# A change to a kernel

A Trainium2 kernel in Tile. Each change is traced through the code before it is run; then its result is given, and at the end why.

## The inputs

From the reference program:

~~~python
D_MODEL = 1024
BATCH = 1
SEQ = 1024
DEPTH = 2
CTX_LEN = 256
GRID_W = 64
MIX_W = D_MODEL
FOURIER_W = MIX_W // 4
FOURIER_GROUPS = 4
FOURIER_GD = FOURIER_W // FOURIER_GROUPS
POOL_W = MIX_W // 4
POOL_WINDOWS = (2, 4, 8, 16)
POOL_GD = POOL_W // len(POOL_WINDOWS)
ATTN_W = MIX_W - FOURIER_W - POOL_W
QK_DIM = 64
V_DIM = 2 * QK_DIM
N_HEADS = ATTN_W // V_DIM
QK_W = N_HEADS * 2 * QK_DIM
Q_BLOCK = 128
ROPE_THETA = 10000.0
EPS = 1e-6
A_OFF = 0
B_OFF = A_OFF + FOURIER_W
Q_OFF = B_OFF + POOL_W
K_OFF = Q_OFF + QK_W
V_OFF = K_OFF + QK_W
G_OFF = V_OFF + ATTN_W
IN_W = G_OFF + MIX_W
DEPTH_2 = 1
CHUNK = 64
SUB = 16
N_SUB = CHUNK // SUB
A_HEADS = 8
A_DK = 128
A_KEY = A_HEADS * A_DK
A_DV = D_MODEL // A_HEADS
B_HEADS = 4
B_KEY = D_MODEL // 2
B_DK = B_KEY // B_HEADS
B_DV = D_MODEL // B_HEADS
B_RANK = 16
B_GATE_NORM = 16.0
C_HEADS = 8
C_DK = 128
C_KEY = C_HEADS * C_DK
C_DV = D_MODEL // C_HEADS
C_CONV = 4
C_QKV = 2 * C_KEY + D_MODEL
D_FF = 4 * D_MODEL
def setup_inputs(seed=0):
    out = dict(first_inputs(seed))
    for name, value in second_inputs(seed + 1).items():
        if name != "x":
            out[name + "_2"] = value
    return out
def setup_inputs(seed=0):
    import zlib
    import numpy as np
    out = dict(_drawn_inputs(seed))
    spreads = {}
    factors = {'qk_norm_g': 8.0, 'lam_vecs': 2.81, 'subln_g': 3.789}
    for name, (base, spread) in spreads.items():
        noise = np.random.default_rng([zlib.crc32(name.encode()), seed]).standard_normal(out[name].shape)
        drawn = base * np.exp(spread * noise) if base else spread * noise
        out[name] = jnp.asarray(drawn.astype(out[name].dtype))
    for name, factor in factors.items():
        out[name] = (out[name] * factor).astype(out[name].dtype)
    return out
~~~

## The kernel

This version passes the check below. Parts that the changes do not touch are left out, as marked.

~~~python
import math
from contextlib import ExitStack, nullcontext
import numpy as np
import concourse.bass as bass
import concourse.tile as tile
from concourse import mybir
F32 = mybir.dt.float32
F32R = mybir.dt.float32r
I32 = mybir.dt.int32
AF = mybir.ActivationFunctionType
ALU = mybir.AluOpType
AX = mybir.AxisListType
ADD, SUB, MUL, MAX, MIN = ALU.add, ALU.subtract, ALU.mult, ALU.max, ALU.min
D = 1024
KT = 8
TX = 1024
TC = 256
T = TX + TC
NTT = T // 128
SEG = ((0, 512), (512, 512), (1024, 256))
# ... lines 21 to 32 stand in the diff
def shape_tables():
    t = {}
    t["ident"] = np.eye(128, dtype=np.float32)
    rows = TX // 64
    row = np.repeat(np.arange(rows), 64).astype(np.float32)
    col = np.tile(np.arange(64), rows).astype(np.float32)
    inv = (np.float32(10000.0) ** (-np.arange(0, 32, 2, dtype=np.float32) / np.float32(32))).astype(np.float32)
# ... lines 40 to 45 left out
    for n, L in (("dft_x", TX), ("dft_c", TC)):
# ... lines 47 to 58 left out
    for tl in range(2):
        for g in range(2):
            w = (2, 4, 8, 16)[tl * 2 + g]
            lo, hi = w // 2, w - w // 2 - 1
            p = slice(g * 64, g * 64 + 64)
            inv_w[p, tl] = 1.0 / w
            for j in range(lo):
                edge[p, tl, j] = w / (j + hi + 1)
            for j in range(16 - hi, 16):
                edge[p, tl, j] = w / (16 - j + lo)
# ... lines 69 to 73 left out
    lv = [i == j] + [(i // m == j // m + 1) & (j // m % 2 == 0) for m in (1, 2, 4, 8, 16)]
    t["lvmask"] = np.tile(np.stack([m.T for m in lv], 1), (4, 1, 1)).astype(np.float32)
# ... lines 76 to 81 left out
    for n, L in enumerate((TX, TC)):
# ... lines 83 to 87 left out
LAG = 3
SOON, EARLY = 600, 2
AHEAD, NAHEAD = 100, 2
LATE = dict(w4=("yt", "ym", "mix", "xn"), w2=("sssq", "ssacc", "ntt", "xts"))
# ... lines 92 to 102 left out
class Model:
    def __init__(self, tc, a, out, ctx, dbg=None, stop=None):
        self.tc, self.nc, self.a, self.out, self.ctx = tc, tc.nc, a, out, ctx
# ... lines 106 to 109 left out
    def grid(self, name, shape, *counts):
        if not counts:
            return self.dr.tile(shape, F32, name=name)
        return [self.grid(f"{name}_{i}", shape, *counts[1:]) for i in range(counts[0])]
    def pool(self, name, bufs=1, space=None, ctx=None, side="left"):
        kw = {"space": space} if space is not None else {}
        if space != bass.MemoryType.DRAM:
            kw.update(side=side, reuse_waits="tile")
        return (ctx or self.ctx).enter_context(self.tc.tile_pool(name=name, bufs=bufs, **kw))
    def ring(self, pool, shape, dt, tag, n, name=None):
        i = self.turns[tag] = (self.turns.get(tag, -1) + 1) % n
        return (pool[i] if isinstance(pool, list) else pool).tile(shape, dt, tag=f"{tag}_{i}", name=name or tag, bufs=1)
    def rsqrt_ops(self, y, x, tmp):
        G = self.nc.gpsimd
        e = self.half.to_broadcast(list(x.shape)) if len(x.shape) == 2 else self.half.unsqueeze(1).to_broadcast(list(x.shape))
        return [lambda: G.tensor_tensor(out=y, in0=x, in1=e, op=ALU.pow),
                lambda: G.tensor_tensor(out=tmp, in0=y, in1=y, op=MUL),
                lambda: G.tensor_tensor(out=tmp, in0=tmp, in1=x, op=MUL),
                lambda: G.tensor_scalar(out=tmp, in0=tmp, scalar1=-0.5, scalar2=1.5, op0=MUL, op1=ADD),
                lambda: G.tensor_tensor(out=y, in0=tmp, in1=y, op=MUL)]
# ... lines 130 to 134 left out
    def split(self, srcs, piece=2):
        nc = self.nc
        out = []
        for blocks in srcs:
# ... lines 139 to 142 left out
            for ap in blocks:
                k, n = ap.shape[0] // 128, ap.shape[1]
                nc.sync.dma_start(out=raw[:, :k, o:o + n], in_=ap.rearrange("(k p) n -> p k n", p=128))
                o += n
            nc.scalar.activation(out=hi[:, :k, :o], in_=raw[:, :k, :o], func=AF.Copy)
# ... lines 148 to 150 left out
    def split_wide(self, ap):
# ... lines 152 to 155 left out
        nc.scalar.activation(out=hi, in_=raw, func=AF.Copy)
# ... lines 157 to 162 left out
        mm(ps, a[0], b[0], start=first, stop=False)
        mm(ps, a[0], b[1], start=False, stop=False)
        mm(ps, a[1], b[0], start=False, stop=last)
    def proj_fm(self, cols, h, segs, evac):
        w = self.load_w(*cols)
        n = sum(c.shape[1] for c in cols)
# ... lines 169 to 176 left out
    def proceed(self, stages=None):
# ... lines 178 to 182 left out
        if stages:
            self.late.append(stages)
    def proj_tm(self, cols, h, segs, evac):
        w = self.load_w(*cols)
        n = sum(c.shape[1] for c in cols)
# ... lines 188 to 195 left out
    def build(self):
        self.cp = self.pool("const")
        self.dr = self.pool("dram", space=bass.MemoryType.DRAM)
# ... lines 199 to 205 left out
    def setup(self):
# ... lines 207 to 211 left out
        self.half = self.ind[:, 4:5]
# ... lines 213 to 217 left out
    def vectors(self, rows, gi):
        nc, cp = self.nc, self.cp
        with ExitStack() as es:
            sp = self.pool("vload", ctx=es)
            tp = self.pool("vps", bufs=1, space=PSUM, ctx=es)
# ... lines 223 to 251 left out
    def block1(self):
# ... lines 253 to 260 left out
        self.x_d = [self.dr.tile([128, 8, T if i < 2 else TX], F32, name=f"x_d{i}") for i in range(3)]
        self.open_h(T)
        with ExitStack() as es:
# ... lines 264 to 267 left out
            mp = self.pool("modp", ctx=es, space=PSUM)
            sp = self.pool("xin", ctx=es)
            tp = self.pool("xps", space=PSUM, ctx=es)
# ... lines 271 to 292 left out
    def block1_constants(self, b1):
# ... lines 294 to 302 left out
        with ExitStack() as es:
            lp_ = self.pool("lam", ctx=es)
            lv = lp_.tile([128, 512], F32, name="lv")
# ... lines 306 to 351 left out
    def mod_stages(self, l, c0, sb, tp, bufs, add, tag="modps", depth=1):
        nc = self.nc
        V = nc.vector
# ... lines 355 to 386 left out
        V.tensor_tensor(out=m, in0=pt, in1=b.unsqueeze(2).to_broadcast([128, 4, 2]), op=ADD)
# ... lines 388 to 391 left out
    def norm_pools(self, es, depth=2, side="left", bps=1):
# ... lines 393 to 406 left out
        ps = self.npp.tile([128, 4, 2], F32, tag="st", name="st", bufs=1)
# ... lines 408 to 413 left out
    def bcast_all(self, rs, ln):
        bp = self.npp.tile([128, 512], F32, tag="bp", name="bp", bufs=self.bps)
# ... lines 416 to 419 left out
        self.nc.tensor.matmul(ps, col.to_broadcast([128, 128]), self.ident, start=True, stop=True)
    def norm_mod(self, l, xk, g, rs=None):
# ... lines 422 to 424 left out
        bp = self.rms_bcast(xk, ln) if rs is None else self.bcast_all(rs, ln)
# ... lines 426 to 438 left out
    def norm_gain(self, xk, gain, g):
        nc, h = self.nc, self.h[g]
        ln = SEG[g][1]
        bp = self.rms_bcast(xk, ln)
# ... lines 443 to 447 left out
    def layer(self, l):
# ... lines 449 to 469 left out
        with ExitStack() as es:
# ... lines 471 to 473 left out
            at = [ap.tile([128, T], F32, name=f"at{f}") for f in range(2)]
# ... lines 475 to 522 left out
            for t in range(NTT):
                v.append(vp.tile([128, 512], F32, tag=f"v_f{t}", name="v_f"))
# ... lines 525 to 578 left out
        V = nc.vector
# ... lines 580 to 583 left out
        st = sp.tile([128, 512], F32, tag="qst", name="qst", bufs=7)[:, :ln]
# ... lines 585 to 601 left out
        V.tensor_scalar(out=ms, in0=stp[:, :nt].rearrange("p t m -> p m t"), scalar1=EPS, scalar2=None, op0=ADD)
# ... lines 603 to 617 left out
        V.tensor_tensor(out=w, in0=st, in1=bc, op=MUL)
# ... lines 619 to 632 left out
    def attention(self, l, es, ak, ps_s, qk_d, v, g_d, y_d, upd):
        nc = self.nc
        V, G, mm = nc.vector, nc.gpsimd, nc.tensor.matmul
# ... lines 636 to 730 left out
        def at(i):
# ... lines 732 to 742 left out
        def step(i):
            new, nxt, dif, trn, done = at(i), at(i + 1), at(i - 1), at(i - LAG), odd(i - LAG - 3)
# ... lines 745 to 753 left out
            def ocopy():
                if done:
# ... lines 756 to 760 left out
                    if done.qt in (3, 7):
                        ends.append([i, key, done.qt])
# ... lines 763 to 768 left out
            def turn_hx():
                t = cx[2]
                if t:
                    if t.qt == 8:
                        t.parts.append(sp.tile([128, 2, 256], F32, tag="p_x", name="p_x", bufs=1))
                    o = t.qt % 2 * 128
                    nc.scalar.activation(out=t.parts[0][:, :, o:o + 128], in_=t.tps[0], func=AF.Copy)
# ... lines 776 to 780 left out
            def ocopy_x():
                if cp:
                    key = cp.hd, 2
                    chunk[key] = sp.tile([128, 256], F32, tag="oX", name="oX", bufs=1)
                    nc.scalar.activation(out=chunk[key], in_=cp.o_ps, func=AF.Copy)
                    ends.append([i + 6 - CTX[1], key, 9])
# ... lines 787 to 809 left out
            def square():
                for e, j, a in each():
                    if j == 0:
                        e.append(self.norm_square(*a, g_d))
            acts = dict(O=ocopy, S1=lambda: scores_m(new, 1), E0=lambda: exps(new, 0), M1=lambda: top(new, 1), k=tick,
# ... lines 815 to 817 left out
                        E1=lambda: exps(new, 1), S0=lambda: scores_m(nxt, 0), M0=lambda: top(nxt, 0),
                        T2=tlast, H2=lambda: turn_h(trn, 2), R=lambda: ratio(new), L2=llast, Q=square,
# ... lines 820 to 830 left out
    def norm_square(self, hd, t0, n, oT, sp, g_d):
# ... lines 832 to 836 left out
        nc.scalar.activation(out=sq[:, :ln], in_=oT[:, :ln], func=AF.Square)
# ... lines 838 to 842 left out
    def norm_rsqrt(self, hd, t0, n, oT, sp, s0, ps, chain):
        V = self.nc.vector
        ms, tmp, rs = (sp.tile([128, 4], F32, tag=f"o{k}", name=f"o{k}", bufs=2)[:, :n] for k in ("ms", "tm", "rs"))
        s = s0[:, t0:t0 + n]
        G = self.nc.gpsimd
        G.tensor_tensor(out=tmp, in0=s, in1=s, op=MUL)
        G.tensor_scalar(out=tmp, in0=tmp, scalar1=EPS, scalar2=None, op0=MUL)
        V.scalar_tensor_tensor(out=ms, in0=ps[:, 2, 0:2 * n:2], scalar=1.0 / 128, in1=tmp, op0=MUL, op1=ADD)
        chain += self.rsqrt_ops(rs, ms, tmp)
        return rs
    def norm_bcast(self, hd, t0, n, oT, sp, rs, ps, half):
        for j in range(2):
            self.bcast(ps[:, 2 + j], rs[:, 2 * half + j:2 * half + j + 1])
    def norm_apply(self, hd, t0, n, oT, sp, gain, ps, half, y_d):
        o = oT[:, 256 * half:256 * half + 256]
        self.nc.vector.scalar_tensor_tensor(out=o, in0=o, scalar=gain, in1=ps[:, 2:4].rearrange("p a b -> p (a b)"), op0=MUL, op1=MUL)
        if half < n // 2 - 1:
# ... lines 860 to 862 left out
    def fourier_pool(self, l, w_in, segs, sp, tp, g_d, y_d, at, wbd, wc, gate, then):
        nc, a = self.nc, self.a
        V, G = nc.vector, nc.gpsimd
        parts = [("dft_x", 0, TX, 6), ("dft_c", TX, TC, 8)][:2 if 2 in segs else 1]
# ... lines 867 to 870 left out
        def column(name):
            t = {}
            def evac(f, g, ps):
# ... lines 874 to 876 left out
                nc.scalar.activation(out=t[f][:, off:off + ln], in_=ps, func=AF.Copy)
# ... lines 878 to 885 left out
        for f in range(2):
# ... lines 887 to 889 left out
            for nm, off, L, ac in parts:
                H = L // 2
                x = at[f][:, off:off + L]
                eo = eo_[:, off:off + L].rearrange("p (j t) -> p j t", j=2)
                V.tensor_copy(out=eo[:, 0, 0:1], in_=x[:, 0:1])
                G.memset(eo[:, 1, 0:1], 0.0)
# ... lines 896 to 898 left out
                x2 = x.rearrange("p (t two) -> p two t", two=2)
# ... lines 900 to 906 left out
                for t in range(H // 128):
# ... lines 908 to 912 left out
                    nc.scalar.activation(out=uv[f, 0][:, i], in_=pv, func=AF.Copy)
                    V.tensor_tensor(out=uv[f, 1][:, i], in0=pv, in1=uv[f, 0][:, i].bitcast(F32), op=SUB)
        gate(0, then)
        y = at
        for nm, off, L, ac in parts:
# ... lines 918 to 929 left out
            for f in range(2):
                mw = mws[f, nm]
                e = sp.tile([128, 512], F32, tag="sg", name="fe", bufs=2)[:, :H]
                alt = self.ind[:, ac:ac + 2].unsqueeze(1).to_broadcast([128, H // 2, 2])
                V.scalar_tensor_tensor(out=e.rearrange("p (t two) -> p t two", two=2), in0=alt, scalar=mw[:, 0:1],
                                       in1=eps[f][:, :H].rearrange("p (t two) -> p t two", two=2), op0=MUL, op1=ADD)
# ... lines 936 to 939 left out
        for f in range(2):
            for g in segs:
                off, n = SEG[g]
                gated(f, off, n, lambda gt: G.tensor_tensor(out=gt, in0=y[f][:, off:off + n], in1=gt, op=MUL))
# ... lines 944 to 975 left out
    def block2(self):
        self.y2_d = self.grid("y2_d", [128, 2, TX], 2, 3)
# ... lines 978 to 984 left out
    def home(self, tag):
        if tag == "y":
            return self.hp
        return self.mp if tag in {RING.get(n, home) for home, names in LATE.items() for n in names} else self.mq
    def wt(self, name, shape=None, dt=F32):
        tag = RING.get(name, "w4")
        return self.home(tag).tile(shape or [128, TX], dt, tag=tag, name=name, bufs=BUFS[tag])
    def wh(self, name, shape=None, dt=F32):
        tag = RING.get(name, "w2")
        return self.home(tag).tile(shape or [128, 512], dt, tag=tag, name=name, bufs=BUFS[tag])
    def st(self, name, shape, dt=F32, bufs=4):
        return (self.mp if name in SMALL else self.mq).tile(shape, dt, tag=f"s_{name}", name=name, bufs=bufs)
    def mixer(self, es):
        nc, a, h = self.nc, self.a, self.h
        self.mp = self.pool("mx", ctx=es)
        mq_es = ExitStack()
# ... lines 1001 to 1007 stand in the diff
        self.g2_d = self.grid("g2_d", [128, 8, 128], 3, 8)
        self.W = W
        self.heads = [dict(y=[None, None], parts=set(), yt={}) for _ in range(4)]
        self.running = {}
        self.mo = {}
        self.np_, self.npp = self, self
# ... lines 1014 to 1017 left out
        end = 1 + max(i for i, n in enumerate(MIX_LAST.split()) if n not in LAST)
        for p, order in zip(range(4), (MIX, MIX, MIX, MIX_LAST)):
            for i, name in enumerate(order.split()):
                if p == 3 and i == end:
# ... lines 1022 to 1030 left out
    def mixer_constants(self, mp):
# ... lines 1032 to 1046 left out
        self.lb = mp.tile([128, 2, 8], F32, name="lb")
# ... lines 1048 to 1054 left out
        nc.vector.tensor_scalar(out=self.lb[:, 0], in0=pr, scalar1=0.0, scalar2=1.0, op0=MAX, op1=MIN)
        nc.vector.tensor_scalar(out=self.lb[:, 1], in0=self.lb[:, 0], scalar1=-1.0, scalar2=1.0, op0=MUL, op1=ADD)
        self.ab = ab
    def piece(self, kind, name, *args):
        key = (kind, name) + args
        if key not in self.running:
            of = getattr(self, kind + name.rstrip("01"))
            self.running[key] = of(*args, *(int(c) for c in name if c.isdigit()))
# ... lines 1063 to 1070 stand in the diff
        if p:
            return
        W, ab = self.W, self.ab
        wgk = self.wh("wgk")[0:16]
        nc.scalar.dma_start(out=wgk, in_=a["gla_w_gk_2"][0])
        sm = self.wt("sm")[0:32]
        w = self.load_w(W[:, 6144:6160], W[:, 10256:10272])
        for g in (0, 1):
# ... lines 1079 to 1081 left out
            nc.scalar.activation(out=sm[:, 512 * g:512 * g + 512], in_=ps[:32], func=AF.Copy)
        self.delta_scalars(ab, sm)
        self.f_d = self.grid("f_d", [128, TX], 4)
        z, e = ([self.wt(n) for _ in range(4)] for n in ("bz", "be"))
        for p in range(4):
            bias = self.vec["gla_b_gk_2"][:, p:p + 1]
            for off in (0, 512):
                ps = self.tpp.tile([128, 512], F32, tag="tp", name="gkp")
                nc.tensor.matmul(ps, wgk[:, 128 * p:128 * p + 128], sm[0:16, off:off + 512], start=True, stop=True)
                nc.vector.tensor_scalar(out=z[p][:, off:off + 512], in0=ps, scalar1=bias, scalar2=None, op0=ADD)
            nc.scalar.activation(out=e[p], in_=z[p], func=AF.Abs)
            nc.scalar.activation(out=e[p], in_=e[p], func=AF.Exp, scale=-1.0)
        for p in range(4):
            nc.scalar.activation(out=e[p], in_=e[p], func=AF.Ln, bias=1.0)
            nc.vector.scalar_tensor_tensor(out=z[p], in0=z[p], scalar=0.0, in1=e[p], op0=MIN, op1=SUB)
        for p in range(4):
            nc.scalar.activation(out=z[p], in_=z[p], func=AF.Exp, scale=1.0 / 16)
# ... lines 1099 to 1105 left out
    def gates(self, p, g0, br, f):
# ... lines 1107 to 1111 left out
        for tt in range(4):
# ... lines 1113 to 1118 left out
            sg = self.wh("gs", [128, 2, 256])
# ... lines 1120 to 1123 left out
            nc.gpsimd.tensor_tensor(out=t, in0=t, in1=gain.unsqueeze(1).to_broadcast([128, 2, 128]), op=MUL)
# ... lines 1125 to 1131 left out
    def out_norm(self, o, p, f0, br, eps, dv):
        nc = self.nc
        V = nc.vector
        n = len(o)
        h = self.heads[p]
        new = h["y"][f0] is None
        if new:
            for i in range(n):
                h["y"][f0 + i] = self.wt(f"y{f0 + i}", [128, 8, 128])
        for cs in (slice(0, 4), slice(4, 8)) if p == 3 and br == 2 else (slice(0, 8),):
            nt = cs.stop - cs.start
            gt = []
            for i in range(n):
                t = self.wt("gt", [128, 8, 128])[:, cs] if nt == 8 else self.wh("gth", [128, 4, 128])
                nc.sync.dma_start(out=t, in_=self.g2_d[br][2 * p + f0 + i][:, cs])
                gt.append(t)
            ss = [self.st("on_ss", [128, 8])[:, :nt] for _ in o]
            ms, rs, tmp = (self.st(f"on_{k}", [128, 8])[:, :nt] for k in ("ms", "rs", "tmp"))
            for i, ot in enumerate(o):
                for c in range(nt):
                    junk = self.st("on_j", [128, 128], bufs=2)
                    nc.scalar.activation(out=junk, in_=ot[:, cs.start + c], func=AF.Square, accum_out=ss[i][:, c:c + 1])
            if n == 2:
                V.tensor_tensor(out=ss[0], in0=ss[0], in1=ss[1], op=ADD)
            if isinstance(eps, float):
                V.tensor_scalar(out=ms, in0=ss[0], scalar1=1.0 / dv, scalar2=eps, op0=MUL, op1=ADD)
            else:
                V.scalar_tensor_tensor(out=ms, in0=ss[0], scalar=1.0 / dv, in1=eps[:, cs], op0=MUL, op1=ADD)
            self.rsqrt(rs, ms, tmp)
            for i, ot in enumerate(o):
                y = h["y"][f0 + i]
                d = y if new else ot
# ... lines 1164 to 1166 left out
                if not new:
                    nc.gpsimd.tensor_tensor(out=y[:, cs], in0=y[:, cs], in1=ot[:, cs], op=ADD)
            yield
    def m_Y(self, p, f):
# ... lines 1171 to 1173 left out
        for g in range(2):
            tp = self.tpp.tile([128, 4, 128], F32, tag="tp", name="ytp")
# ... lines 1176 to 1179 left out
            else:
                t = self.wt("yt", [128, 2, 512], F32R)
# ... lines 1182 to 1184 left out
            nc.scalar.activation(out=hi, in_=tp, func=AF.Copy)
# ... lines 1186 to 1190 left out
    def m_Aq(self, p):
        nc = self.nc
        q = self.heads[p]["aq"] = [self.wt("aq") for _ in range(2)]
# ... lines 1194 to 1203 left out
            yield
    def m_Af(self, p):
        nc = self.nc
        f_, k = self.heads[p]["af"], self.heads[p]["ak"] = [[self.wt(n) for _ in range(2)] for n in ("af", "ak")]
        def ev(f, g, ps):
            s = slice(512 * g, 512 * g + 512)
# ... lines 1210 to 1216 stand in the diff
        cols = self.W[:, 2048 + 256 * p:2048 + 256 * p + 256]
        if p:
            self.heads[p]["av"] = self.values(cols)
            return
        v = self.heads[p]["av"] = [self.wt("v0", [128, 8, 128]) for _ in range(2)]
        return self.by_segment(lambda segs: self.values(cols, v, segs))
# ... lines 1223 to 1227 left out
    def m_Bk(self, p):
        qk = self.heads[p]["bqk"] = [self.wt("bq"), self.wt("bk")]
        def ev(f, g, ps):
            self.nc.scalar.activation(out=qk[f][:, 512 * g:512 * g + 512], in_=ps, func=AF.Copy)
# ... lines 1232 to 1234 left out
    def m_GB(self, p):
        h = self.heads[p]
        z = self.wt("bz")
# ... lines 1238 to 1240 left out
    def values(self, cols, v=None, segs=(0, 1)):
        v = v or [self.wt("v", [128, 8, 128]) for _ in range(2)]
        def evac(t, ps):
            for i in range(2):
                self.nc.scalar.activation(out=v[i][:, t], in_=ps[:, 128 * i:128 * i + 128], func=AF.Copy)
        self.proj_tm([cols], self.h, segs, evac)
        return v
    def gla(self, q_, P_, k_, v, o):
        nc = self.nc
        V, G, mm = nc.vector, nc.gpsimd, nc.tensor.matmul
# ... lines 1251 to 1258 stand in the diff
            G.memset(AT, 0.0)
            G.memset(acc, 0.0)
            Qb, Kb = ([self.wh(n) for _ in range(2)] for n in "QK")
            def small(lv, K, Q):
                ps = self.lvp.tile([128, 4, 32], F32, tag="lv", name="lv")
                for c in range(4):
                    for b in range(4):
                        s = slice(c * 128 + 32 * b, c * 128 + 32 * b + 32)
                        mm(ps[32 * b:32 * b + 32, c], K[:, s], Q[:, s], start=True, stop=True, tile_position=(0, 32 * b))
                V.copy_predicated(out=acc, mask=self.lvmask[:, lv].bitcast(I32).unsqueeze(1).to_broadcast([128, 4, 32]), data=ps)
            small(0, k, q)
            for lv, m in enumerate((1, 2, 4, 8, 16, 32, 64)):
                Q, K = Qb[lv % 2], Kb[lv % 2]
                def half(t, u):
                    return t.rearrange("p (n two m) -> p n two m", two=2, m=m)[:, :, u]
                if lv < 2:
                    V.tensor_tensor(out=Q, in0=q, in1=P, op=MUL)
# ... lines 1276 to 1284 stand in the diff
                    ps = self.lvp.tile([128, 4, 32], F32, tag="lv", name="lv32")
                    for c in range(4):
                        for b in (0, 2):
                            s = c * 128 + 32 * b
                            mm(ps[32 * b:32 * b + 32, c], K[:, s:s + 32], Q[:, s + 32:s + 64], start=True, stop=True, tile_position=(0, 32 * b))
                    for b in (0, 2):
                        nc.scalar.activation(out=AT[32 * b:32 * b + 32, :, 32 * b + 32:32 * b + 64], in_=ps[32 * b:32 * b + 32], func=AF.Copy)
                else:
                    ps = self.lvp.tile([128, 4, 64], F32, tag="lv", name="lv64")
                    for c in range(4):
                        s = c * 128
# ... lines 1296 to 1314 stand in the diff
                nc.tensor.transpose(tp[:, c], kd[:, c * 128:(c + 1) * 128], self.ident)
            nc.scalar.activation(out=kt, in_=tp, func=AF.Copy)
            per = 4 // ndv
            dv = 128 * ndv
            for c in range(4):
                gc = 4 * hf + c
                if c % per == 0:
                    ops = self.op_.tile([128, per, dv], F32, tag="o", name="ops")
                for i in range(ndv):
                    dst = ops[:, c % per, 128 * i:128 * i + 128]
                    if gc:
                        mm(dst, qd[:, c * 128:c * 128 + 128], state[:, 128 * i:128 * i + 128], start=True, stop=False)
                    mm(dst, AT[:, c], v[i][:, gc], start=gc == 0, stop=True)
                if c % per == per - 1:
                    for i in range(ndv):
                        nc.scalar.activation(out=o[i][:, gc - per + 1:gc + 1], in_=ops[:, :, 128 * i:128 * i + 128], func=AF.Copy)
                if gc < 7:
                    sps = self.spp.tile([128, 256], F32, tag="s", name="sps")
                    for i in range(ndv):
                        mm(sps[:, 128 * i:128 * i + 128], kt[:, c], v[i][:, gc], start=True, stop=True)
                    new = self.st("gst", [128, 256], bufs=2)
# ... lines 1336 to 1343 stand in the diff
        nc, mp = self.nc, self.mq
        V = nc.vector
        ps = self.tpp.tile([128, 8, 32], F32, tag="tp", name="dsp")
        for c in range(8):
            nc.tensor.transpose(ps[:, c], sm[:, c * 128:(c + 1) * 128], self.ident[:32, :32])
        x = mp.tile([128, 8, 8], F32, name="ds_x")
# ... lines 1350 to 1352 left out
        V.tensor_tensor(out=x, in0=ps[:, :, 16:24], in1=ab[:, 1].unsqueeze(1).to_broadcast([128, 8, 8]), op=ADD)
        nc.scalar.activation(out=e, in_=x, func=AF.Abs)
        nc.scalar.activation(out=e, in_=e, func=AF.Exp, scale=-1.0)
        nc.scalar.activation(out=e, in_=e, func=AF.Ln, bias=1.0)
        V.scalar_tensor_tensor(out=x, in0=x, scalar=0.0, in1=e, op0=MAX, op1=ADD)
        ea = mp.tile([128, 8], F32, name="ds_ea")
        nc.scalar.activation(out=ea, in_=ab[:, 0], func=AF.Exp)
        V.scalar_tensor_tensor(out=x, in0=x, scalar=-1.0, in1=ea.unsqueeze(1).to_broadcast([128, 8, 8]), op0=MUL, op1=MUL)
        ps2 = self.tpp.tile([128, 2, 64], F32, tag="tp", name="dsb")
# ... lines 1362 to 1364 left out
        V.tensor_copy(out=bb, in_=ps2)
        self.bcum = bb[:, 0].rearrange("p (a b) -> p a b", b=8)
        kd = mp.tile([128, 64], F32, name="ds_kd")
        V.tensor_tensor(out=kd, in0=bb[:, 1], in1=bb[:, 0], op=SUB)
        nc.scalar.activation(out=kd, in_=kd, func=AF.Exp)
        self.kds = kd.rearrange("p (a b) -> p a b", b=8)
# ... lines 1371 to 1376 left out
        two = self.wh("dst2")[:, :128].rearrange("p (j h c) -> p j h c", j=2, h=8)
        V.tensor_copy(out=two[:, 0], in_=self.bcum.rearrange("p c h -> p h c"))
        V.tensor_scalar(out=two[:, 1], in0=self.eb.rearrange("p c h -> p h c"), scalar1=-1.0, scalar2=None, op0=MUL)
        tp = self.tpp.tile([128, 128], F32, tag="tp", name="dst")
        nc.tensor.transpose(tp, two.rearrange("p j h c -> p (j h c)"), self.ident)
        rows = self.wh("dsr")[:, :128]
        V.tensor_copy(out=rows, in_=tp)
        self.dec_d = self.dr.tile([2, 8, TX], F32, name="dec_d")
        nc.sync.dma_start(out=self.dec_d.rearrange("j h (c t) -> (j h c) t", t=128), in_=rows)
    def conv(self, p, part):
        nc, V = self.nc, self.nc.vector
        out = [self.wt("cvo") for _ in range(2)]
# ... lines 1389 to 1393 left out
        def evac(f, g, ps):
            o = out[f][:, 512 * g:512 * g + 512]
            nc.scalar.activation(out=o, in_=ps, func=AF.Copy, scale=tap(3, f))
            if g == 0:
                last[f] = self.st("c_e", [128, 3], bufs=2)
                nc.scalar.activation(out=last[f], in_=ps[:, 509:512], func=AF.Copy)
# ... lines 1400 to 1407 left out
    def sumsq_tokens(self, t, nm):
        nc = self.nc
        ps = self.tpp.tile([128, 8, 2], F32, tag="tp", name=nm)
        for g in range(2):
            sq = self.wh("sqt")
            nc.scalar.activation(out=sq, in_=t[:, 512 * g:512 * g + 512], func=AF.Square)
# ... lines 1414 to 1428 left out
    def m_CP(self, p, f):
        nc = self.nc
        V, G, mm = nc.vector, nc.gpsimd, nc.tensor.matmul
# ... lines 1432 to 1434 left out
        d = self.wt("D", [128, 8, 128])
        nc.sync.dma_start(out=d.rearrange("p c t -> p (c t)"), in_=self.dec_d[0, hd].partition_broadcast(128))
        for g in range(2):
            cs = slice(4 * g, 4 * g + 4)
            V.tensor_tensor(out=d[:, cs], in0=d[:, cs], in1=self.bcum[:, cs, hd:hd + 1].to_broadcast([128, 4, 128]), op=SUB)
            V.tensor_tensor(out=d[:, cs], in0=d[:, cs], in1=self.dmin.unsqueeze(1).to_broadcast([128, 4, 128]), op=MIN)
            nc.scalar.activation(out=d[:, cs], in_=d[:, cs], func=AF.Exp)
        kd = self.wt("kd", [128, 8, 128])
        ms, rs, tmp = self.st("on_ms", [128, 8]), self.st("on_rs", [128, 8]), self.st("on_tmp", [128, 8])
        for g in range(2):
            tp = self.tpp.tile([128, 4, 128], F32, tag="tp", name="ktp2")
# ... lines 1446 to 1448 left out
            nc.scalar.activation(out=kd[:, 4 * g:4 * g + 4], in_=tp, func=AF.Copy)
        for c in range(8):
            junk = self.st("on_j", [128, 128], bufs=2)
            nc.scalar.activation(out=junk, in_=kd[:, c], func=AF.Square, accum_out=ms[:, c:c + 1])
        V.tensor_scalar(out=ms, in0=ms, scalar1=EPS, scalar2=None, op0=ADD)
        bR, nk = (h[n][f] for n in ("bR", "nk"))
        V.reciprocal(out=bR, in_=ms)
        V.tensor_tensor(out=bR, in0=bR, in1=self.beta[:, :, hd], op=MUL)
        G.tensor_tensor(out=kd, in0=kd, in1=self.kds[:, :, hd:hd + 1].to_broadcast([128, 8, 128]), op=MUL)
        m_ = self.wt("Mt", [128, 8, 128])
        for g in range(2):
            cs = slice(4 * g, 4 * g + 4)
            kk = self.lvp.tile([128, 4, 128], F32, tag="lv", name="kk")
# ... lines 1462 to 1466 left out
            G.tensor_tensor(out=m_[:, cs], in0=m_[:, cs], in1=bR[:, cs].unsqueeze(2).to_broadcast([128, 4, 128]), op=MUL)
# ... lines 1468 to 1470 left out
        V.tensor_tensor(out=nk, in0=ms, in1=rs, op=MUL)
        h["Mt"][f], h["D"][f], h["KD"][f] = m_, d, kd
    def m_I(self, p):
        nc = self.nc
        V, G = nc.vector, nc.gpsimd
        md, ud = self.heads[p]["md"], self.heads[p]["ud"]
        mr = self.wt("mr", [128, 32, 32])
# ... lines 1478 to 1485 left out
        G.memset(mr.rearrange("p a b -> p (a b)")[:, 0:1024:33], -1.0)
        for i in range(1, 32):
            n, m = (i + 1) // 2, i + 1
            V.tensor_tensor(out=tr[:, :n, :m], in0=ur[:, :n, :m], in1=mr[:, :m, i].unsqueeze(1).to_broadcast([128, n, m]), op=MUL)
            V.tensor_reduce(out=ur[:, :n, i], in_=tr[:, :n, :m], axis=AX.X, op=ADD, negate=True)
        nc.scalar.activation(out=us, in_=ur, func=AF.Copy)
        for e in range(2):
            nc.sync.dma_start(out=ud.rearrange("h c b (j two) i -> two (h c b) j i", two=2)[e], in_=us[64 * e:64 * e + 64])
    def m_U(self, p, f):
        nc = self.nc
        V, G, mm = nc.vector, nc.gpsimd, nc.tensor.matmul
        h = self.heads[p]
        ud, Mt = h["ud"], h["Mt"][f]
        u = self.wt("U", [128, 8, 128])
        t = self.wh("T2", [128, 8, 64])
        yb = self.wh("Y2", [128, 8, 64])
        G.memset(u, 0.0)
        G.memset(t, 0.0)
        for b in range(4):
            P = slice(32 * b, 32 * b + 32)
            nc.sync.dma_start(out=u[P, :, 32 * b:32 * b + 32], in_=ud[f, :, b].rearrange("c j i -> j c i"))
            V.transpose(out=t[P, :, 32 * (b % 2):32 * (b % 2) + 32], in_=u[P, :, 32 * b:32 * b + 32])
        yp = self.lvp.tile([128, 8, 32], F32, tag="lv", name="yp")
# ... lines 1509 to 1514 left out
        tp = self.lvp.tile([128, 8, 32], F32, tag="lv", name="tp21")
        up = self.lvp.tile([128, 8, 32], F32, tag="lv", name="up12")
# ... lines 1517 to 1521 left out
        V.tensor_scalar(out=t[32:64, :, 0:32], in0=tp[32:64], scalar1=-1.0, scalar2=None, op0=MUL)
        for b in (0, 2):
            V.tensor_scalar(out=u[32 * b:32 * b + 32, :, 32 * b + 32:32 * b + 64], in0=up[32 * b:32 * b + 32], scalar1=-1.0, scalar2=None, op0=MUL)
        yp = self.lvp.tile([128, 8, 64], F32, tag="lv", name="yp64")
        for c in range(8):
            mm(yp[64:128, c], Mt[0:64, c, 64:128], t[0:64, c], start=True, stop=True, tile_position=(0, 64))
        V.tensor_copy(out=yb[64:128], in_=yp[64:128])
        up = self.lvp.tile([128, 8, 64], F32, tag="lv", name="up64")
        for c in range(8):
            mm(up[0:64, c], yb[64:128, c], u[64:128, c, 64:128], start=True, stop=True, tile_position=(64, 0))
        V.tensor_scalar(out=u[0:64, :, 64:128], in0=up[0:64], scalar1=-1.0, scalar2=None, op0=MUL)
        h["U"][f] = u
    def m_CQ(self, p, f):
        nc = self.nc
        V, mm = nc.vector, nc.tensor.matmul
# ... lines 1537 to 1539 left out
        v = h["cv"][f] = self.wt("cvt", [128, 8, 128])
        for g in range(2):
            tp = self.tpp.tile([128, 4, 128], F32, tag="tp", name="vtp")
# ... lines 1543 to 1546 left out
            V.tensor_tensor(out=v[:, cs], in0=tp, in1=h["nk"][f][:, cs].unsqueeze(2).to_broadcast([128, 4, 128]), op=MUL)
        ps = self.sumsq_tokens(qT[f], "qss")
        ep = self.st("c_eps", [128, 8], bufs=4)
        V.tensor_scalar(out=ep, in0=ps[:, :, 0], scalar1=EPS, scalar2=EPS * 128, op0=ADD, op1=MUL)
        h["eps"][f] = ep
        PT = D[f]
        qd = h["qd"][f] = self.wt("qd")
        nc.sync.dma_start(out=qd, in_=self.dec_d[1, hd].partition_broadcast(128))
        for g in range(2):
            cs = slice(4 * g, 4 * g + 4)
            qk = self.lvp.tile([128, 4, 128], F32, tag="lv", name="qk")
# ... lines 1558 to 1564 left out
    def m_D(self, p, f):
        nc = self.nc
        V, mm = nc.vector, nc.tensor.matmul
# ... lines 1568 to 1570 left out
        o = h["oC"][f] = self.wt("co", [128, 8, 128])
        st = None
        for c in range(8):
# ... lines 1574 to 1591 left out
            if c % 4 == 3:
                nc.scalar.activation(out=o[:, c - 3:c + 1], in_=ops, func=AF.Copy)
            if c < 7:
                sp = self.spp.tile([128, 128], F32, tag="s", name="csp")
                mm(sp, KD[:, c], vn, start=True, stop=True)
                new = self.st("c_st", [128, 128], bufs=3)
                if c == 0:
                    V.tensor_scalar(out=new, in0=sp, scalar1=-1.0, scalar2=None, op0=MUL)
                else:
                    V.scalar_tensor_tensor(out=new, in0=st, scalar=self.al[:, c, hd:hd + 1], in1=sp, op0=MUL, op1=SUB)
                st = new
            if c % 4 == 3:
# ... lines 1604 to 1617 stand in the diff
        y = [Tiles(o["y"][j] + [self.heads[3]["yt"][f, g][j] for f in range(2)]) for j in range(2)]
        for wb in range(4):
            t = self.wt("mix", [128, 2, 512])
            o["mix"] += [t[:, 0], t[:, 1]]
            def evac(f, g, ps):
                self.nc.vector.tensor_copy(out=t[:, f], in_=ps)
            self.proj_fm([self.a["w_out_2"][0][:, 256 * wb:256 * wb + 256]], {g: y}, (g,), evac)
            yield
    def o_N(self, g):
        nc, V = self.nc, self.nc.vector
        off, ln = SEG[g]
        mix = self.mo[g]["mix"]
        bp = self.rms_bcast(mix, ln)
        x2 = self.mo[g]["x2"] = []
        for k in range(8):
            if k % 2 == 0:
                t = self.wt("xn", [128, 2, 512])
                nc.scalar.dma_start(out=t, in_=self.x_d[2][:, k:k + 2, off:off + ln])
            x = t[:, k % 2]
            V.scalar_tensor_tensor(out=mix[k], in0=mix[k], scalar=self.vec["ln_mix_post_2"][:, k:k + 1], in1=bp, op0=MUL, op1=MUL)
            nc.gpsimd.tensor_tensor(out=x, in0=x, in1=mix[k], op=ADD)
            self.dbg(f"xm_{k}_{g}", x)
            x2.append(x)
        self.new_h(g)
        self.norm_gain(x2, self.vec["ln_mlp_pre_2"], g)
    def o_X(self, g):
        nc = self.nc
# ... lines 1645 to 1651 stand in the diff
                nc.scalar.activation(out=st, in_=ps.rearrange("p a b -> p (a b)"), func=AF.Copy)
                nc.scalar.dma_start(out=self.x2_t[off // 128 + t][:, 512 * q:512 * q + 512], in_=st)
    def mlp(self):
        nc, a = self.nc, self.a
        V = nc.vector
        with ExitStack() as es:
            self.pp = self.pool("pp", bufs=4, space=PSUM, ctx=es)
            gp = self.pool("hid", ctx=es)
            ap = self.pool("dnp", space=PSUM, ctx=es)
            fp = self.fp
            for th in range(2):
                for fh in range(2):
                    hid = []
                    for wb in range(8):
# ... lines 1666 to 1672 stand in the diff
                            V.tensor_tensor(out=hl, in0=r, in1=hh.bitcast(F32), op=SUB)
                            hid.append((hh, hl))
                        c0 = 2048 * fh + 256 * wb
                        with self.tc.high_priority(offset=AHEAD) if th + fh == 0 and wb < NAHEAD else nullcontext():
                            self.proj_fm([a["w_up_2"][0][:, c0:c0 + 256]], self.h, (th,), evac_u)
                    if fh == 0:
# ... lines 1679 to 1683 left out
                    for ob in range(2):
                        os_ = slice(512 * ob, 512 * ob + 512)
                        ps = [ap.tile([128, 512], F32, tag=f"dn{t}", name=f"dn{t}", bufs=1) for t in range(4)]
                        for kk in range(16):
                            r0 = 2048 * fh + 128 * kk
                            w = self.split_wide(a["w_down_2"][0][r0:r0 + 128, os_])
                            for t in range(4):
                                ts = slice(128 * t, 128 * t + 128)
                                self.mm3(ps[t], (hid[kk][0][:, ts], hid[kk][1][:, ts]), w, kk == 0, kk == 15)
                        for t in range(4):
# ... lines 1694 to 1699 left out
                            nc.scalar.activation(out=sq, in_=d, func=AF.Square, accum_out=ss[:, t, ob:ob + 1])
# ... lines 1701 to 1705 left out
                for t in range(4):
                    row = 512 * th + 128 * t
                    xt = (self.wt("y0") if t % 2 else gp.tile([128, D], F32, tag="fx", name="fx", bufs=2))
# ... lines 1709 to 1718 left out
_OUTS = [((1, 1024, 1024), "float32")]
def kernel(**inputs):
# ... lines 1721 to 1726 left out
    for name, value in given.items():
        v = np.ascontiguousarray(value)
        arrays[f"in_{name}_dram"] = v
        args[name] = nc.dram_tensor(f"in_{name}_dram", v.shape, mybir.dt.from_np(v.dtype), kind="ExternalInput").ap()
    shape, dtype = _OUTS[0]
    out = nc.dram_tensor("out_0_dram", shape, mybir.dt.from_np(np.dtype(dtype)), kind="ExternalOutput").ap()
# ... lines 1733 to 1736 left out
~~~

## The check

Each version is built for the chip and then run in the instruction-level simulator with its race detector on. The run must end, and the outputs must be finite and agree with the reference within bounds. A version can fail by a data race, a semaphore race, a deadlock, NaN or inf, wrong values, a read of memory that it has not written, or a refusal by the build. The simulator fills memory that was never written with NaN and refuses most reads of bytes that still belong to an earlier tile. Tile gives a tile its slot at its first write; tiles of one tag take their slots in the order in which the code first writes them, while other ready work may be reordered; a deadlock over slots is found when the kernel is built.

## Change 1, to the kernel above

~~~diff
--- before.py
+++ after.py
@@ -21,12 +21,12 @@
 EPS = 1e-6
 HILO, RAW = 6, 4
 BUFS = dict(w4=16, w2=8, y=2, gs=2, sqt=1)
-MIX = ("Aq Af GA0 GA0 gA0 gA1 n Bk GA1 GA1 NA0 NA1 Bv GB gB0 GB gB1 Ck CP0 CP1 NB Cv I Cq U0 gA0+ CQ0 D0 D0 "
-        "U1 CQ1 D1 gC1 D1 gA1+ gC0 NC0 NC1 Y0 Y0 Y1 Av+ Y1")
+MIX = ("Aq Af GA0 gA0 GA0 Bk GA1 gA1 GA1 n NA0 NA1 Bv GB gB0 GB gB1 Ck CP0 CP1 Cv I Cq NB U0 gC0 CQ0 D0 D0 U1 CQ1 D1 "
+       "gC1 D1 Av+ Aq+ NC0 NC1 Y0 Y0 Y1 Y1")
 MIX_FIRST = "Av Aq Av Aq"
 MIX_LAST = ("Af Aq Av GA0 GA0 Bk GA1 NA0 GA1 Bv NA1 GB GB Ck CP0 CP1 Cv I gB1 Cq U0 U1 CQ0 D0 D0 CQ1 gB0 gC0 D1 "
-        "gC1 NB NC1 NC0 D1 L0 Y0 Y1 P0 NC0 NC1 P0 Y0 P0 P0 Y1 N0 X0 L1 P1 P1 P1 P1 N1 X1")
-RING = {"y0": "y", "y1": "y", "v0": "y", "gs": "gs", "sqt": "sqt"}
+        "gC1 NB NC1 NC0 D1 L0 Y0 Y1 P0 NC0 NC1 P0 Y0 P0 P0 Y1 L1 N0 X0 P1 P1 P1 P1 N1 X1")
+RING = {"y0": "y", "y1": "y", "v0": "y", "ye": "y", "gs": "gs", "sqt": "sqt"}
 LAST = "L0 L1 P0 P1 N0 N1 X0 X1".split()
 PSUM = bass.MemoryType.PSUM
 ENGINES = {mybir.EngineType.PE, mybir.EngineType.Activation, mybir.EngineType.DVE, mybir.EngineType.Pool}
@@ -1001,7 +1001,8 @@
         mp = self.mq = self.pool("mxe", ctx=mq_es, side="right")
         self.pp = self.pool("pp", bufs=3, space=PSUM, ctx=es)
         self.lvp = self.pool("lvp", bufs=1, space=PSUM, ctx=es)
-        self.tpp = self.pool("tpp", bufs=2, space=PSUM, ctx=es)
+        self.tpp = self.pool("tpp", bufs=1, space=PSUM, ctx=es)
+        self.gpp = self.pool("gpp", bufs=1, space=PSUM, ctx=es)
         self.op_ = self.pool("op", bufs=1, space=PSUM, ctx=es)
         self.spp = self.pool("spp", bufs=1, space=PSUM, ctx=es)
         W = a["w_in_2"][0]
@@ -1063,8 +1064,10 @@
         if self.running[key]:
             next(self.running[key], None)
     def tile(self, shape, dt, tag, name, bufs):
-        if tag in ("bp", "st"):
-            return self.tpp.tile([128, 512] if tag == "bp" else shape, dt, tag="tp", name=name)
+        if tag == "bp":
+            return self.gpp.tile([128, 512], dt, tag="P", name=name)
+        if tag == "st":
+            return self.tpp.tile(shape, dt, tag="tp", name=name)
         return self.wh(name) if shape[1] == 512 else self.st(name, shape, bufs=1)
     def m_n(self, p):
         nc, a, h = self.nc, self.a, self.h
@@ -1210,7 +1213,7 @@
             lb, ml = self.lb[:, 0, 2 * p + f:2 * p + f + 1], self.lb[:, 1, 2 * p + f:2 * p + f + 1]
             nc.scalar.activation(out=f_[f][:, s], in_=ps, func=AF.Sigmoid)
             nc.scalar.activation(out=k[f][:, s], in_=ps, func=AF.Sigmoid, scale=-1.0)
-            nc.gpsimd.tensor_scalar(out=f_[f][:, s], in0=f_[f][:, s], scalar1=ml, scalar2=lb, op0=MUL, op1=ADD)
+            nc.scalar.activation(out=f_[f][:, s], in_=f_[f][:, s], func=AF.Identity, scale=ml, bias=lb)
             nc.gpsimd.tensor_scalar(out=k[f][:, s], in0=k[f][:, s], scalar1=ml, scalar2=None, op0=MUL)
         self.proj_fm([self.W[:, 1024 + 256 * p:1024 + 256 * p + 256]], self.h, (0, 1), ev)
     def m_Av(self, p):
@@ -1251,8 +1254,16 @@
         ndv = len(v)
         o += [self.wt("o", [128, 8, 128]) for _ in range(ndv)]
         state = None
+        both, at = [P_], self.wt("F")
+        for n in (512, 256, 128, 64, 32, 16):
+            both.append(at[:, TX - 2 * n:TX - n])
+            two = both[-2].rearrange("p (n two) -> p two n", two=2)
+            G.tensor_tensor(out=both[-1], in0=two[:, 0], in1=two[:, 1], op=MUL)
         for hf in range(2):
-            q, P, k = (t[:, 512 * hf:512 * hf + 512] for t in (q_, P_, k_))
+            q, k, F = (t[:, 512 * hf:512 * hf + 512] for t in (q_, k_, P_))
+            P = self.gpp.tile([128, 512], F32, tag="P", name="P")
+            nc.scalar.activation(out=P, in_=F, func=AF.Copy)
+            Fs = [t[:, t.shape[1] // 2 * hf:t.shape[1] // 2 * (hf + 1)] for t in both]
             S = self.wh("S")
             AT = self.wh("AT", [128, 4, 128])
             acc = self.st("acc", [128, 4, 32], bufs=2)
@@ -1276,9 +1287,9 @@
                 else:
                     V.tensor_tensor(out=half(Q, 1), in0=half(q, 1), in1=half(P, 1), op=MUL)
                 if lv in (1, 2):
-                    V.tensor_tensor(out=K, in0=k, in1=S, op=MUL)
+                    G.tensor_tensor(out=K, in0=k, in1=S, op=MUL)
                 elif lv:
-                    V.tensor_tensor(out=half(K, 0), in0=half(k, 0), in1=half(S, 0), op=MUL)
+                    G.tensor_tensor(out=half(K, 0), in0=half(k, 0), in1=half(S, 0), op=MUL)
                 if m <= 16:
                     small(lv + 1, K if lv else k, Q)
                 elif m == 32:
@@ -1296,19 +1307,21 @@
                         mm(ps[0:64, c], K[:, s:s + 64], Q[:, s + 64:s + 128], start=True, stop=True)
                     nc.scalar.activation(out=AT[0:64, :, 64:128], in_=ps[0:64], func=AF.Copy)
                 n = 512 // (2 * m)
-                tl = half(P, 0)[:, :, m - 1:m].to_broadcast([128, n, m])
+                tl = Fs[lv].rearrange("p (n two) -> p two n", two=2)[:, 0].unsqueeze(2).to_broadcast([128, n, m])
                 tu = half(P, 1)[:, :, m - 1:m].to_broadcast([128, n, m])
                 if m == 1:
                     G.memset(S, 1.0)
-                    G.tensor_copy(out=half(S, 0), in_=half(P, 1))
+                    G.tensor_copy(out=half(S, 0), in_=half(F, 1))
                 else:
-                    G.tensor_tensor(out=half(S, 0), in0=half(S, 0), in1=tu, op=MUL)
-                G.tensor_tensor(out=half(P, 1), in0=half(P, 1), in1=tl, op=MUL)
+                    V.tensor_tensor(out=half(S, 0), in0=half(S, 0), in1=tu, op=MUL)
+                V.tensor_tensor(out=half(P, 1), in0=half(P, 1), in1=tl, op=MUL)
             for b in range(4):
                 nc.scalar.activation(out=AT[32 * b:32 * b + 32, :, 32 * b:32 * b + 32], in_=acc[32 * b:32 * b + 32], func=AF.Copy)
             qd, kd = Qb[1], Kb[1]
             V.tensor_tensor(out=qd, in0=q, in1=P, op=MUL)
-            V.tensor_tensor(out=kd, in0=k, in1=S, op=MUL)
+            G.tensor_tensor(out=kd, in0=k, in1=S, op=MUL)
+            end = self.st("g_e", [128, 4], bufs=2)
+            V.tensor_copy(out=end, in_=P[:, 127:512:128])
             kt = self.wh("kt", [128, 4, 128])
             tp = self.tpp.tile([128, 4, 128], F32, tag="tp", name="ktp")
             for c in range(4):
@@ -1336,8 +1349,7 @@
                     if gc == 0:
                         V.tensor_copy(out=new[:, :dv], in_=sps[:, :dv])
                     else:
-                        e = c * 128 + 127
-                        V.scalar_tensor_tensor(out=new[:, :dv], in0=state[:, :dv], scalar=P[:, e:e + 1], in1=sps[:, :dv], op0=MUL, op1=ADD)
+                        V.scalar_tensor_tensor(out=new[:, :dv], in0=state[:, :dv], scalar=end[:, c:c + 1], in1=sps[:, :dv], op0=MUL, op1=ADD)
                     state = new
             yield
     def delta_scalars(self, ab, sm):
@@ -1604,14 +1616,12 @@
                 yield
     def o_L(self, g):
         off, ln = SEG[g]
-        y = []
-        for j in range(2):
-            ts = []
-            for k in range(0, 6, 2):
-                t = self.wt("ym", [128, 2, 512], F32R)
+        y = [[], []]
+        for k in range(0, 6, 2):
+            for j in range(2):
+                t = self.wt("ye" if g and k == 0 else "ym", [128, 2, 512], F32R)
                 self.nc.gpsimd.dma_start(out=t, in_=self.y2_d[j][k // 2][:, :, off:off + ln])
-                ts += [t[:, 0], t[:, 1]]
-            y.append(ts)
+                y[j] += [t[:, 0], t[:, 1]]
         self.mo[g] = dict(y=y, mix=[])
     def o_P(self, g):
         o = self.mo[g]
@@ -1645,7 +1655,7 @@
         off, x2 = SEG[g][0], self.mo[g]["x2"]
         for t in range(4):
             for q in range(2):
-                ps = self.tpp.tile([128, 4, 128], F32, tag="tp", name="xtp")
+                ps = (self.gpp.tile([128, 4, 128], F32, tag="P", name="xtp") if q else self.tpp.tile([128, 4, 128], F32, tag="tp", name="xtp"))
                 for j in range(4):
                     nc.tensor.transpose(ps[:, j], x2[4 * q + j][:, t * 128:(t + 1) * 128], self.ident)
                 st = self.wh("xts")
@@ -1666,7 +1676,7 @@
                         def evac_u(f, g, ps):
                             r = fp.tile([128, 512], F32, tag="mr", name="mr", bufs=3)
                             nc.scalar.activation(out=r, in_=ps, func=AF.Relu)
-                            V.tensor_tensor(out=r, in0=r, in1=ps, op=MUL)
+                            nc.scalar.activation(out=r, in_=r, func=AF.Square)
                             i = len(hid)
                             hh, hl = ((fp if i < FIRST else gp).tile([128, 512], F32R, tag=f"{n}{i}", name=n, bufs=1) for n in ("hid_hi", "hid_lo"))
                             nc.scalar.activation(out=hh, in_=r, func=AF.Copy)
~~~

### Trace

1. The hunks in order, without judgement.
- Lists: `MIX` is reordered. `gA0+` and `gA1+` go and `Aq+` comes. `MIX_LAST` changes only in its second line, where `L1` moves before `N0`. `RING` sends `ye` to tag `y`.
- PSUM: `tpp` goes from 2 slots to 1, and `gpp` with 1 is new.
- `tile()`: `bp` goes to `gpp` tag `P`; `st` stays on `tpp`.
- `m_Af`: the affine moves from GpSimd to ScalarE Identity.
- `gla`: a `w4` tile `F` holds product levels, `P` becomes a PSUM copy, and engines are swapped.
- `gla` end: a small tile `g_e` holds the chunk decays for the state update.
- `o_L`: loop order and `ye`. `o_X`: `xtp` alternates pools. `evac_u`: Square replaces a multiply.

2. PSUM space. `pp` 3, `lvp` 1, `tpp` 1, `gpp` 1, `op` 1, `spp` 1 make 8 banks. The Trainium skill gives 8 banks of 2 KiB per partition. `P` is [128, 512] F32, 2048 bytes, one bank. It fits.

3. Does GpSimd touch PSUM through `P`? The skill's PSUM page forbids it, and also forbids two PSUM tensor inputs on VectorE.
- `G.tensor_copy(out=half(S, 0), in_=half(F, 1))` reads `F`, a slice of `P_` in SBUF.
- `G.tensor_tensor(out=half(K, 0), ...)` and the `kd` line read `k` and `S`, both SBUF.
- `V.tensor_tensor(out=half(P, 1), in0=half(P, 1), in1=tl, op=MUL)` has one PSUM input, since `tl` comes from `Fs` in SBUF.
- `half(S, 0)` times `tu`, `Q` and `qd` each have one PSUM input. PSUM writes are F32.
All are legal.

4. Product levels. `both[1]` is `at[:, 0:512]`, `both[2]` is 512:768, and the last, n=16, is 992:1008. There are seven entries for lv 0..6, disjoint: `both[0]` is `P_` itself, and the other six are each written by GpSimd before the next reads it.
For lv=0, hf=1, `Fs[0]` is columns 512:1024 of `P_`; its even elements are n=256 lower factors. For lv=3 (m=8), `both[3]` has 128 entries, 64 per half, 32 even ones; n = 512/16 = 32. For lv=6, 16 entries give 8 per half and 4 even; n=4. The entry is the product of the lower block, which is what `half(P, 0)[:, :, m - 1:m]` held. The values agree.

5. `end`. `P[:, 127:512:128]` gives four columns, copied after the last level; `end[:, c:c + 1]` equals the old `P[:, e:e + 1]` with e = 128c+127. It is written before its readers.

6. Can one `gpp` slot deadlock? `P` is allocated and last read inside one `hf` trip, before `yield`. `bp` and `xtp` are coded outside such a trip, so none needs a later tile to be finished. In `tpp`, printed users such as `dsp`, `ktp2`, `vtp` and `qss` read their tile before the next is written in code. Lines 1350-1352 and 1371-1376 are left out. No cycle shows.

7. `w4` slots. At `n` for p=0 the live ones are two `o`, `bq`, `bk`, `sm`, four `bz`, four `be`: 13 of 16. In a later `GA1`, at most: aq 2, af 2, ak 2, v 2, bq and bk 2, o 2, F 1 make 13. There is room on the printed lines.

8. `ye`. `o_L(1)` now follows `Y1`, so both `y` slots, last read by the `Y` pieces of p=3, can be released. Sizes are 4 KiB each. The order inside `y[j]` stays k = 0, 2, 4. It holds.

9. Other operands. `ml` and `lb` are [128, 1] F32 in SBUF; ScalarE takes pointer scale and bias, so `f*ml + lb` is unchanged. `Square` of `relu(ps)` equals `relu(ps)*ps`. Both are sound.

10. Piece lists: who writes each p's gates? `piece` calls `getattr(self, kind + name.rstrip("01"))` with the digit as argument, so `gA0` leads to `gates(p, g0, br, f)`. Inside, `t` is multiplied by `gain.unsqueeze(1).to_broadcast([128, 2, 128])` in each of four `tt` trips: two token tiles by 128 columns, times four, is 8 token tiles of one 128-wide head. This reads as f picking the head, and one call as filling one tile [128, 8, 128] of `g2_d`, at 2p+f. The store itself is in the left-out lines.

11. Coverage before the change. `zip(range(4), (MIX, MIX, MIX, MIX_LAST))`: `gA0 gA1` run for p=0, 1, 2. The suffix `+` is handled in lines left out; with `Av+` beside `MIX_FIRST`'s `Av` it reads as the piece for p+1. So at p=2, `gA0+` and `gA1+` covered p=3. `MIX_LAST` itself lists `gB0 gB1 gC0 gC1` and no `gA`.

12. Coverage after the change. p=0, 1 and 2 each meet `gA0` and `gA1` before `NA0`. At p=2 the only `+` names are `Av+ Aq+`. At p=3 the first line of `MIX_LAST` is unchanged: `Af Aq Av GA0 GA0 Bk GA1 NA0 GA1 Bv NA1 GB GB ...`. The second line adds no `gA` either. No printed list calls `gA0` or `gA1` for p=3.

13. Does anything read those tiles? `NA0` at p=3 reaches `out_norm` with br=0: `nc.sync.dma_start(out=t, in_=self.g2_d[br][2 * p + f0 + i][:, cs])`, which is `g2_d[0][6]`; `NA1` reads `g2_d[0][7]`. `g2_d` is a DRAM grid with a separate tile per head, filled by nothing else printed. The load takes a tile with no writer. Its data would go into `y` of p=3 and on through `Y0` and `P0` to the output.

14. Could the left-out lines cover it? Lines 1014-1017 and 1022-1030 hold the rest of the driver and are unseen, as is most of `gates`. The old list bought p=3's A gates with the `+` entries, and `MIX_LAST` lists every other per-p piece, so no hidden fill is indicated.

15. Weighing. The product levels, PSUM operands, banks and slots hold on the printed lines. The dropped `gA0+ gA1+` leave `g2_d[0][6]` and `g2_d[0][7]` unwritten on every schedule, and the first contact is the gate load of `NA0` at p=3. The forecast is a read of never-written memory; NaN in the output would be its consequence if the read itself were let through.

Verdict before the run: it reads memory that it has not written, or goes out of bounds (chance of passing: 22 in 100).

### Result

The version produced NaN or inf.

~~~text
NonfiniteError: g2_d_0_6_14436 has 131072 nan elements, 100%
~~~

## Trying a fix

Step 12 found the fault: `g2_d_0_6` is `g2_d[0][6]`, head 0 of p=3 in branch A, and 131072 = 128 * 8 * 128 is the whole tile. Its sibling from step 13 needs `gA1`. `MIX_LAST` must supply both calls before their readers, for p=3 alone.

~~~diff
--- before.py
+++ after.py
@@ -25,5 +25,5 @@
        "gC1 D1 Av+ Aq+ NC0 NC1 Y0 Y0 Y1 Y1")
 MIX_FIRST = "Av Aq Av Aq"
-MIX_LAST = ("Af Aq Av GA0 GA0 Bk GA1 NA0 GA1 Bv NA1 GB GB Ck CP0 CP1 Cv I gB1 Cq U0 U1 CQ0 D0 D0 CQ1 gB0 gC0 D1 "
+MIX_LAST = ("Af Aq Av GA0 gA0 GA0 Bk GA1 gA1 NA0 GA1 Bv NA1 GB GB Ck CP0 CP1 Cv I gB1 Cq U0 U1 CQ0 D0 D0 CQ1 gB0 gC0 D1 "
         "gC1 NB NC1 NC0 D1 L0 Y0 Y1 P0 NC0 NC1 P0 Y0 P0 P0 Y1 L1 N0 X0 P1 P1 P1 P1 N1 X1")
 RING = {"y0": "y", "y1": "y", "v0": "y", "ye": "y", "gs": "gs", "sqt": "sqt"}
~~~

`gA0` and `gA1` now run for p=3 ahead of `NA0` and `NA1`, so both gate tiles have writers. The positions resemble the new `MIX`, between steps of `GA0` and after the first `GA1`, and `h` is still in use by later projections. The `gs` ring keeps 2 slots. The left-out body of `gates` could need other slots, and the NaN may have hidden a wrong value or a race; both seem less likely than a pass. Chance of passing: 85 in 100.

The patched version passed the check.

The run confirms that the two calls give every gate tile of p=3 a writer, and that slots, races and values pass with them. It did not test either call alone, and the patched version was not run on a chip. The patch cures the fault and gives up nothing of change 1. That one call fills one whole tile was inferred in step 10, since the store in `gates` is left out. The pass bears it out, as `MIX_LAST` calls `gA0` and `gA1` once each. Putting `gA0+ gA1+` back into `MIX` would be another place to mend; it was not tried with change 1.

## Why change 1 failed

The deciding rule is the check's: memory that was never written holds NaN, and a load ahead of any writer reads it. Before the change, `gA0+` and `gA1+` in `MIX` at p=2 protected the load by running ahead for p=3, as their use shows; the code that reads the `+` is left out.

On a chip (not run) the code settles the harm: those bytes would be whatever DRAM held, and they would gate two heads and reach the output.

The trace in hindsight. The forecast named the right fault, though under another class: the run ended as NaN or inf, not as the read of unwritten memory that the verdict named. Steps 11 to 13 decided it. The message reports NaN in the DRAM tile itself, where step 15 spoke of NaN in the output as a consequence of the read.

Recounted: 8 banks, the level sizes 512 down to 16, and both counts of 13.

Steps 10, 11 and 14 rested on left-out lines for the store in `gates`, the meaning of `+` and the rest of the driver; the result settles that no hidden line filled head 6. The patched version keeps the rest of change 1, so the doubts over slots, PSUM operands and product levels are settled for the check. No second fault showed.

To carry over. When a hand-written schedule of pieces is reordered, list for each trip, the last one with its own list above all, which piece writes each DRAM tile that a later piece loads; when an entry that worked ahead for the next trip is removed, that trip needs a piece of its own that writes the tile before the load, unless it already has one, as p=1 and p=2 did here.
